# A change to a kernel

A Trainium2 kernel in Tile. Each change is traced through the code before it is run; then its result is given, and at the end why.

## The inputs

From the reference program:

~~~python
D_MODEL = 1024
BATCH = 1
SEQ = 512
DEPTH = 2
D_FF = 4 * D_MODEL
EPS = 1e-6
NEG_BIG = -1e30
M_HEADS = 4
M_DIM = D_MODEL // 16
M_WIDTH = M_HEADS * M_DIM
M_CONV = 4
M_CHUNK = 128
A_HEADS = 4
A_DIM = D_MODEL // 16
A_WIDTH = A_HEADS * 2 * A_DIM
ROT_DIM = A_DIM // 4
ROPE_THETA = 500000.0
Q_BLOCK = 128
H_HEADS = 4
H_DK = D_MODEL // 16
H_DV = D_MODEL // 16
H_WIDTH = H_HEADS * H_DV
H_CHUNK = 64
D_MIX = M_WIDTH + A_WIDTH + H_WIDTH
M_COLS = 4 * M_WIDTH + 2 * M_HEADS
A_COLS = 3 * A_WIDTH
H_COLS = 4 * H_WIDTH
D_IN = M_COLS + A_COLS + H_COLS
kernel_name = 'hymba_style_mlstm_diffattn_hgrn2'
_drawn_inputs = setup_inputs
def setup_inputs(seed: int = 0) -> dict:
    key = jax.random.key(seed)
    ks = jax.random.split(key, 20)
    f32 = jnp.float32
    nrm = lambda k, shp, s: jax.random.normal(k, shp, f32) * s
    f_bias = jnp.broadcast_to(jnp.linspace(3.0, 6.0, M_HEADS, dtype=f32), (DEPTH, M_HEADS))
    mlstm_gate_b = jnp.stack([nrm(ks[4], (DEPTH, M_HEADS), 0.1), f_bias + nrm(ks[5], (DEPTH, M_HEADS), 0.1)], axis=1)
    return {
        'x': jax.random.normal(ks[0], (BATCH, SEQ, D_MODEL), f32),
        'norm1_g': 1.0 + nrm(ks[1], (DEPTH, D_MODEL), 0.02),
        'w_in': nrm(ks[2], (DEPTH, D_MODEL, D_IN), D_MODEL ** -0.5),
        'mlstm_conv_w': nrm(ks[3], (DEPTH, M_CONV, 2 * M_WIDTH), M_CONV ** -0.5),
        'mlstm_gate_b': mlstm_gate_b,
        'mlstm_norm_g': 1.0 + nrm(ks[6], (DEPTH, M_DIM), 0.02),
        'diff_q_norm_g': 1.0 + nrm(ks[7], (DEPTH, A_DIM), 0.02),
        'diff_k_norm_g': 1.0 + nrm(ks[8], (DEPTH, A_DIM), 0.02),
        'diff_lambda': nrm(ks[9], (DEPTH, 4, A_DIM), 0.1),
        'diff_subln_g': 1.0 + nrm(ks[10], (DEPTH, 2 * A_DIM), 0.02),
        'hgrn_lb_param': nrm(ks[11], (DEPTH, H_HEADS * H_DK), 1.0),
        'hgrn_norm_g': 1.0 + nrm(ks[12], (DEPTH, H_DV), 0.02),
        'w_out': nrm(ks[13], (DEPTH, D_MIX, D_MODEL), D_MIX ** -0.5),
        'norm2_g': 1.0 + nrm(ks[14], (DEPTH, D_MODEL), 0.02),
        'w_up': nrm(ks[15], (DEPTH, D_MODEL, D_FF), D_MODEL ** -0.5),
        'w_down': nrm(ks[16], (DEPTH, D_FF, D_MODEL), D_FF ** -0.5),
    }
def setup_inputs(seed=0):
    import zlib
    import numpy as np
    out = dict(_drawn_inputs(seed))
    spreads = {}
    factors = {'mlstm_norm_g': 8.0,
     'diff_q_norm_g': 4.968,
     'diff_k_norm_g': 4.705,
     'diff_subln_g': 4.471,
     'hgrn_lb_param': 3.101,
     'hgrn_norm_g': 8.0}
    for name, (base, spread) in spreads.items():
        noise = np.random.default_rng([zlib.crc32(name.encode()), seed]).standard_normal(out[name].shape)
        drawn = base * np.exp(spread * noise) if base else spread * noise
        out[name] = __import__('jax').numpy.asarray(drawn.astype(out[name].dtype))
    for name, factor in factors.items():
        out[name] = (out[name] * factor).astype(out[name].dtype)
    return out
~~~

## The kernel

This version passes the check below. Parts that the changes do not touch are left out, as marked.

~~~python
import math
from contextlib import ExitStack
import concourse.bass as bass
import concourse.tile as tile
from concourse import mybir
from concourse._compat import with_exitstack
F32 = mybir.dt.float32
F32R = mybir.dt.float32r
U8 = mybir.dt.uint8
AF = mybir.ActivationFunctionType
ALU = mybir.AluOpType
AX = mybir.AxisListType
P = 128
D = 1024
T = 512
NT = T // P
KT = D // P
DEPTH = 2
DFF = 4 * D
EPS = 1e-6
NEG = -1e30
LEVELS = (1, 2, 4, 8, 16, 32, 64)
C_IDENT, C_TRI, C_UM, C_NM, C_BO, C_COS, C_SIN = 0, 128, 256, 384, 896, 898, 930
C_N = 962
S4 = 1024
WP = 1056
WARM = 2
RB = 3
COLS = dict(mq=0, mk=256, mv=512, mo=768, aq=1032, ak=1544, av=2056, hq=2568, hf=2824, hi=3080)
def const_arrays():
    import numpy as np
    c = np.zeros((P, C_N), np.float32)
    r = np.arange(P)
    c[:, C_IDENT:C_IDENT + P] = np.eye(P)
    c[:, C_TRI:C_TRI + P] = r[:, None] <= r[None, :]
    c[:, C_UM:C_UM + P] = np.where(r[:, None] <= r[None, :], 0.0, -NEG)
    c[:, C_NM + 384:C_NM + 512] = np.where(r[None, :] <= r[:, None], 0.0, NEG)
    c[:64, C_BO] = 1.0
    c[64:, C_BO + 1] = 1.0
    half = 8
    inv = (np.float32(500000.0) ** (-np.arange(half, dtype=np.float32) / np.float32(half))).astype(np.float32)
    ang = (np.arange(T, dtype=np.float32)[:, None] * inv[None, :]).astype(np.float32)
    for base, f in ((C_COS, np.cos), (C_SIN, np.sin)):
        tab = f(ang.astype(np.float64)).astype(np.float32).reshape(NT, P, half)
        c[:, base:base + NT * half] = tab.transpose(1, 0, 2).reshape(P, NT * half)
    m = np.zeros((P, len(LEVELS), 64), np.float32)
    for li, n in enumerate(LEVELS):
        blk = np.arange(64) // n
        m[:, li] = ((r[:, None] // n) == 2 * blk[None, :])
    return c, m
@with_exitstack
def hybrid_kernel(ctx, tc, x, norm1_g, w_in, conv_w, gate_b, mlstm_g, qn_g, kn_g, lam_v, subln_g,
                  lb_param, hgrn_g, w_out, norm2_g, w_up, w_down, cst, msk, out):
    nc = tc.nc
    nc.scalar.preload_act_table_set('natural_log_exp_and_others')
    pool = ctx.enter_context(tc.tile_pool(name="main", bufs=1))
    pp = ctx.enter_context(tc.tile_pool(name="ps", bufs=1, space=bass.MemoryType.PSUM))
    uid = [0]
    def sb(shape, tag, dt=F32, bufs=1):
        uid[0] += 1
        return pool.tile(shape, dt, name=f"{tag}_{uid[0]}", tag=tag, bufs=bufs)
    def ps(tag):
        uid[0] += 1
        return pp.tile([P, 512], F32, name=f"p{tag}_{uid[0]}", tag=tag, bufs={"mm": 4, "hx": 1, "ax": 2, "pv": 1}[tag])
    act = nc.scalar.activation
    V = nc.vector
    mm = nc.tensor.matmul
    xs = [pool.tile([P, D], F32, name=f"x{i}", tag=f"x{i}") for i in range(NT)]
    cs = pool.tile([P, C_N], F32, name="cst", tag="cst")
    big = pool.tile([P, 15 * S4], F32, name="big", tag="big")
    def view(v, shape):
        if len(shape) == 1:
            return v
        names = "abcd"[:len(shape)]
        kw = {k: d for k, d in zip(names[1:], shape[1:])}
        return v.rearrange(f"p ({' '.join(names)}) -> p {' '.join(names)}", **kw)
    def slab(a, n, shape=None, off=0):
        return view(big[:, a * S4 + off:a * S4 + off + n], shape or (n,))
    def pair(tag, dt=F32):
        return sb([P, 2 * S4], tag, dt)
    with tc.high_priority():
        nc.sync.dma_start(out=cs[:, 0:P], in_=cst[:, 0:P])
        for a in range(2):
            nc.sync.dma_start(out=xs[0][:, a * 512:(a + 1) * 512], in_=x[0, 0:P, a * 512:(a + 1) * 512])
        warm = slab(14, 512)
        V.memset(warm, 0.0)
        wp = ps("pv")
        for _ in range(WARM):
            mm(wp, warm[:, 0:P], warm, start=True, stop=True)
    def load_x(i):
        nc.sync.dma_start(out=xs[i], in_=x[0, i * P:(i + 1) * P, :])
    mk = pool.tile([P, len(LEVELS), 64], U8, name="msk", tag="msk")
    ident = cs[:, C_IDENT:C_IDENT + P]
# ... lines 94 to 97 left out
    sel = pool.tile([P, 4], F32R, name="sel", tag="sel")
    def bc(ap, n):
        return ap.unsqueeze(len(ap.shape)).broadcast_to(list(ap.shape) + [n])
    def rep(ap, n):
        return ap.unsqueeze(1).broadcast_to([ap.shape[0], n] + list(ap.shape[1:]))
    def flat(t):
        names = "abcd"[:len(t.shape) - 1]
        return t if len(names) == 1 else t.rearrange(f"p {' '.join(names)} -> p ({' '.join(names)})")
    def rsqrt_mean(ss, n, width):
        v = sb([P, width], f"rv{width}", bufs=4 - width // 8)
        y = sb([P, width], f"ry{width}", bufs=4 - width // 8)
        t = sb([P, width], f"rt{width}", bufs=4 - width // 8)
        V.tensor_scalar(v, ss, 1.0 / n, EPS, op0=ALU.mult, op1=ALU.add)
        act(t, v, AF.Ln)
        act(y, t, AF.Exp, scale=-0.5)
        V.tensor_mul(t, y, y)
        V.tensor_mul(t, t, v)
        V.tensor_scalar(t, t, -0.5, 1.5, op0=ALU.mult, op1=ALU.add)
        V.tensor_mul(y, y, t)
        return y
    def sigmoid(dst, src, neg=-1.0):
        act(dst, src, AF.Exp, scale=neg)
        act(dst, dst, AF.Ln, bias=1.0)
        act(dst, dst, AF.Exp, scale=-1.0)
    def load_params(l):
        R = 25
        rows = sb([R, P], "r2", bufs=RB)
        q = nc.sync
        q.dma_start(out=rows[0:16], in_=conv_w[l].rearrange("j (c p) -> (j c) p", p=P))
# ... lines 127 to 137 left out
        def finish():
            pt = ps("hx")
# ... lines 140 to 151 left out
            for w in range(2):
# ... lines 153 to 157 left out
                V.tensor_mul(tb[:, 3], sin, rep(g1, NT))
                tabs.append(tb)
            V.tensor_mul(lv[:, 0], lv[:, 0], lv[:, 1])
            V.tensor_mul(lv[:, 1], lv[:, 2], lv[:, 3])
# ... lines 162 to 166 left out
            V.tensor_scalar(nlam, nlam, -lambda_init, 0.0, op0=ALU.add, op1=ALU.add)
            sm = sb([P, DEPTH, 2], "lbsm", bufs=2)
            lr = pc[:, 21:25].rearrange("p (d c) -> p d c", c=2)
            mx = sb([P, 2], "lbmx")
            V.tensor_max(mx, lr[:, 0], lr[:, 1])
            V.tensor_sub(sm, lr, rep(mx, DEPTH))
            act(sm, sm, AF.Exp)
            V.tensor_add(mx, sm[:, 0], sm[:, 1])
            V.reciprocal(mx, mx)
            V.tensor_mul(sm, sm, rep(mx, DEPTH))
            lb = sb([P, 2, 2], "lb", bufs=2)
            V.tensor_copy(lb[:, 0], sm[:, 0])
            for d in range(1, l + 1):
                V.tensor_add(lb[:, 0], lb[:, 0], sm[:, d])
            V.tensor_sub(lb[:, 0], lb[:, 0], sm[:, 0])
            V.tensor_scalar(lb[:, 1], lb[:, 0], -1.0, 1.0, op0=ALU.mult, op1=ALU.add)
            return dict(pc=pc, tabs=tabs, nlam=nlam, lb=lb, gb=gb)
        return finish
    gcols = {}
    def load_gains(l):
        rows = sb([2 * KT, P], "r2", bufs=RB)
        for a, g in enumerate((norm1_g, norm2_g)):
            nc.scalar.dma_start(out=rows[a * KT:(a + 1) * KT], in_=g[l].rearrange("(k p) -> k p", p=P))
        pt = ps("hx")
        nc.tensor.transpose(pt[:, 0:2 * KT], rows, ident[0:2 * KT, 0:2 * KT])
        gcols[l] = sb([P, 2 * KT], "gcol", bufs=2)
        V.tensor_copy(gcols[l], pt[:, 0:2 * KT])
    def panel(src, n, gain, prio=None, queue=nc.sync):
        w = src.shape[0] // P * n
        raw = sb([P, WP], "wraw", bufs=2)
        hi = sb([P, WP], "whi", F32R, bufs=3)
        lo = sb([P, WP], "wlo", F32R, bufs=3)
        def v3(t):
            return t[:, 0:w].rearrange("p (k n) -> p k n", n=n)
        with tc.high_priority(prio):
            queue.dma_start(out=v3(raw), in_=src.rearrange("(k p) n -> p k n", p=P))
            if gain is None:
                for a in range(0, w, w // 2):
                    ch = slice(a, a + w // 2)
                    nc.scalar.copy(hi[:, ch], raw[:, ch])
                    V.tensor_sub(lo[:, ch], raw[:, ch], hi[:, ch].bitcast(F32))
            else:
                l, c0 = gain
                for k in range(w // n):
                    ch = slice(k * n, (k + 1) * n)
                    g = gcols[l][:, c0 + k:c0 + k + 1]
                    act(hi[:, ch], raw[:, ch], AF.Copy, scale=g)
                    V.scalar_tensor_tensor(lo[:, ch], raw[:, ch], g, hi[:, ch].bitcast(F32),
                                           op0=ALU.mult, op1=ALU.subtract)
        return v3(hi), v3(lo)
    def nat_mm(pt, n, sh, sl, wh, wl, kts, first, last):
        nk = len(kts)
        for j, (a, b) in enumerate(kts):
            mm(pt[:, :n], sh(a), wh[:, b], start=first and j == 0, stop=False)
            mm(pt[:, :n], sh(a), wl[:, b], start=False, stop=False)
            mm(pt[:, :n], sl(a), wh[:, b], start=False, stop=last and j == nk - 1)
    def t_mm(pt, wh, wl, c, hh, hl, tok, first, last):
        col = slice(c * P, (c + 1) * P)
        for k in range(4):
            mm(pt, wh[:, k, col], hh[:, k, tok], start=first and k == 0, stop=False)
            mm(pt, wh[:, k, col], hl[:, k, tok], start=False, stop=False)
            mm(pt, wl[:, k, col], hh[:, k, tok], start=False, stop=last and k == 3)
    def by_tok(t, i):
        return lambda k: t[k // 4][:, k % 4, i * P:(i + 1) * P]
    def by_tile(t, i):
        return lambda k: t[:, i, k]
    def mean_sq(i, ss, scratch, a):
        c = slice(a * 512, a * 512 + 512)
        act(scratch, xs[i][:, c], AF.Square, accum_out=ss[:, a:a + 1])
        if a == 0:
            return None
        v = sb([P, 1], "nv", bufs=4)
        V.tensor_scalar(v, ss[:, 0:1], ss[:, 1:2], 1.0 / D, op0=ALU.add, op1=ALU.mult)
        V.tensor_scalar(v, v, EPS, 0.0, op0=ALU.add, op1=ALU.add)
        return v
    def rsqrt(y, v):
        t = sb([P, 1], "nt", bufs=4)
        act(t, v, AF.Ln)
        act(y, t, AF.Exp, scale=-0.5)
        V.tensor_scalar(t, y, y, v, op0=ALU.mult, op1=ALU.mult)
        V.tensor_scalar(t, t, -0.5, 1.5, op0=ALU.mult, op1=ALU.add)
        V.tensor_mul(y, y, t)
    def split_T(i, hh, hl, a):
        pt = ps("ax")
        for k in range(4):
            nc.tensor.transpose(pt[:, k * P:(k + 1) * P], xs[i][:, (a * 4 + k) * P:(a * 4 + k + 1) * P], ident)
        pv = pt.rearrange("p (k t) -> p k t", k=4)
        dh = hh[a][:, :, i * P:(i + 1) * P]
        nc.scalar.copy(dh, pv)
        V.tensor_sub(hl[a][:, :, i * P:(i + 1) * P], pv, dh.bitcast(F32))
    def hgrn_levels(st):
        q, f, k = st["q"], st["f"], st["k"]
        DG = slab(0, 2 * S4, (2, 8, P))
        yc, yd = st["yc"], st["yd"]
        qts = [view(yc[:, S4:], (2, 512)), view(yd[:, S4:], (2, 512))]
        E, at = {1: f}, 0
        for m in (2, 4, 8, 16, 32, 64, P):
            n = T // m
            E[m] = view(yd[:, at:at + 2 * n], (2, n))
            at += 2 * n
        def half(t, w, m):
            return flat(t).rearrange("p (b w m) -> p b w m", w=2, m=m)[:, :, w]
        def ends(m, w):
            return flat(E[m]).rearrange("p (b w) -> p b w", w=2)[:, :, w]
        def pads(n):
            for g in range(2):
                rw = slice(g * 64, g * 64 + 64)
                nc.scalar.copy(qts[n % 2][rw, g].rearrange("p (b m) -> p b m", m=LEVELS[n]), half(q, 1, LEVELS[n])[rw])
        def first():
            for b in range(2):
                nc.gpsimd.memset(qts[b][64:128, 0], 0.0)
                nc.gpsimd.memset(qts[b][0:64, 1], 0.0)
            qk = slab(7, S4, (2, T))
            V.tensor_mul(qk, q, k)
            V.tensor_mul(q, q, f)
            pads(0)
            dp = ps("hx")
            for p in range(2):
                for j in range(NT):
                    c = (p * 4 + j) * 2
                    mm(dp[:, c:c + 2], qk[:, p, j * P:(j + 1) * P], bones, start=True, stop=True)
            dd = sb([P, 2, 8], "mgt")
            V.tensor_copy(flat(dd), dp[:, 0:16])
# ... lines 290 to 293 left out
        def level(n):
            def go():
                m = LEVELS[n]
                for p in range(2):
                    pt = ps(("hx", "ax")[p])
                    for j in range(NT):
                        mm(pt[:, j * P:(j + 1) * P], k[:, p, j * P:(j + 1) * P],
                           qts[n % 2][:, :, p * 256 + j * 64:p * 256 + (j + 1) * 64], start=True, stop=True)
                    dst = DG[:, p].rearrange("p r (b w m) -> p r b w m", w=2, m=m)[:, :, :, 1]
                    V.copy_predicated(dst, rep(mk[:, n].rearrange("p (b m) -> p b m", m=m), 8),
                                      pt.rearrange("p (r b m) -> p r b m", r=8, m=m))
# ... lines 305 to 309 left out
        kT = [slab(2, 512, (4, P), off=512 * a) for a in range(2)]
        k0, q3 = (slab(3, 2 * P, (2, P), off=2 * P * a) for a in range(2))
        def far():
            for p in range(2):
                V.tensor_scalar(k0[:, p], k[:, p, 0:P], E[P][:, p, 1:2], 0.0, op0=ALU.mult, op1=ALU.add)
                V.tensor_scalar(q3[:, p], q[:, p, 3 * P:], E[P][:, p, 2:3], 0.0, op0=ALU.mult, op1=ALU.add)
            for a in range(2):
                pt = ps(("hx", "ax")[a])
                for p in range(2):
                    tiles = (k[:, p, 0:P], k[:, p, 2 * P:3 * P]) if a == 0 else (k0[:, p], k[:, p, P:2 * P])
                    for i, t in enumerate(tiles):
                        nc.tensor.transpose(pt[:, (2 * p + i) * P:(2 * p + i + 1) * P], t, ident)
                nc.scalar.copy(flat(kT[a]), pt)
        st["blocks"] = DG, kT, q3
        first()
        steps.extend([level(n) for n in range(len(LEVELS))] + [far])
    def hgrn_out(st, mixH):
        DG, (k128, k256), q3 = st["blocks"]
        q, v, sg = st["q"], st["hv"], st["sg"]
        states = slab(4, 768, (6, P))
        nc.gpsimd.memset(states, 0.0)
        for n, base in ((4, 0), (2, 4)):
            pt = ps("hx")
# ... lines 333 to 345 left out
        ss = sb([P, NT, 4], "hss")
        sq = view(st["yd"][:, 0:S4], (NT, 256))
        for j in range(NT):
            po = ps("hx")
# ... lines 350 to 368 left out
    def mlstm_gates(st):
# ... lines 370 to 372 left out
        t1 = sb([P, NT, 4], "mg1")
        t2 = sb([P, NT, 4], "mg2")
# ... lines 375 to 377 left out
        act(t1, t1, AF.Exp, scale=-1.0)
        act(lf, t1, AF.Ln, bias=1.0)
# ... lines 380 to 382 left out
        V.tensor_scalar(t2, fg, 0.0, 0.0, op0=ALU.min, op1=ALU.add)
# ... lines 384 to 388 left out
        fp = ps("hx")
        mm(fp[:, 0:16], tri, flat(lf), start=True, stop=False)
        mm(fp[:, 0:16], tri[:, P - 1:P].broadcast_to([P, P]), flat(pf), start=False, stop=True)
        F = sb([P, NT, 4], "mF")
# ... lines 393 to 395 left out
        tp = ps("hx")
        for j in range(NT):
            nc.tensor.transpose(tp[0:4, j * P:(j + 1) * P], c[:, j], ident)
        rows = [st["yc"][0:4, S4:S4 + T], st["yc"][0:4, S4 + T:]]
# ... lines 400 to 405 left out
        M = rows[cur]
# ... lines 407 to 410 left out
        np_ = ps("hx")
# ... lines 412 to 415 left out
        act(em, em, AF.Exp, scale=-1.0)
# ... lines 417 to 424 left out
        return dict(c=c, M=M2, em=em, we=we)
    def mlstm_conv(st, prm):
        raw, cv = st["raw"], st["cv"]
        w = prm["pc"]
        for c in range(4):
            def wt(j):
                return w[:, j * 4 + c:j * 4 + c + 1]
            V.tensor_scalar(cv[:, c], raw[:, c], wt(3), 0.0, op0=ALU.mult, op1=ALU.add)
# ... lines 433 to 445 left out
    def mlstm(st, gs, mixM, done):
# ... lines 447 to 450 left out
        C = slab(7, 260, (2, 130))
        far = slab(7, 520, (2, 2, 2, 65), off=260)
        nc.gpsimd.memset(C, 0.0)
        pt = ps("ax")
# ... lines 455 to 460 left out
        pt = ps("hx")
# ... lines 462 to 470 left out
            pt = ps("hx")
# ... lines 472 to 475 left out
        off = (0, 256, 384, 640)
        ss = sb([P, NT, 4], "mss")
        for h in range(4):
            g, t = h % 2, h // 2
            mb = ps("ax")
# ... lines 481 to 483 left out
            PT = slab(0, 768, off=768 * (h % 2))
# ... lines 485 to 491 left out
                sp = ps(("hx", "ax")[j % 2])
                mm(sp[:, 0:n], kz[:, g, t, j * P:(j + 1) * P], cv[:, t, j * P:j * P + n], start=True, stop=True)
                V.tensor_mul(PT[:, off[j]:off[j] + n], sp[:, 0:n], PT[:, off[j]:off[j] + n])
            po = ps("pv")
# ... lines 496 to 515 left out
        with tc.high_priority():
            y = rsqrt_mean(flat(ss), 64, 16)
            for i in range(NT):
# ... lines 519 to 521 left out
                done(i)
    def qk_tile(pt, i, r, tab, raw):
        with tc.high_priority():
            act(flat(raw), pt, AF.Copy, scale=r)
# ... lines 526 to 535 left out
        V.tensor_add(x2, t[:, 2], t[:, 3])
    def k_turn(raw, dst, gcol):
        tp = ps("ax")
        rf = flat(raw)
        for h in range(4):
            nc.tensor.transpose(tp[:, h * P:(h + 1) * P], rf[:, h * P:(h + 1) * P], ident)
        act(dst, tp.rearrange("p (h t) -> p h t", h=4), AF.Copy, scale=gcol)
    def attention(st, prm):
        kT, qn, qz, v = st["kT"], st["q_nat"], st["qz"], st["av"]
        tiles = {}
# ... lines 546 to 548 left out
        def q_turn(i, a):
            tp = ps("hx")
            rf = qn[:, i].rearrange("p g d -> p (g d)")
            for h in range(2):
                cols = slice((2 * a + h) * P, (2 * a + h + 1) * P)
                nc.tensor.transpose(tp[:, h * P:(h + 1) * P], rf[:, cols], ident)
            tv = tp[:, 0:2 * P].rearrange("p (h t) -> p h t", h=2)
            for c in range(2):
                rw = slice(c * 64, c * 64 + 64)
                act(qz[rw, a, :, c], tv[rw], AF.Copy, scale=prm["pc"][rw, 18:19])
# ... lines 559 to 561 left out
                tiles[i] = (ps("pv"), sb([P, 4, 2], "als", bufs=2), sb([P, 4, 2], "anm", bufs=2))
# ... lines 563 to 565 left out
                sp = ps("ax")
# ... lines 567 to 580 left out
            tp = ps("ax")
# ... lines 582 to 604 left out
        q_turn(0, 1)
        mixed = None
        for u, unit in enumerate(units):
            if u + 1 < len(units):
                scores(*units[u + 1])
                i, h = units[u + 1]
                if h % 2 and i + 1 < NT:
                    q_turn(i + 1, h // 2)
            turn = values(*unit)
            if mixed:
                mixed()
            mixed = turn
        late.append(mixed)
    def mix_T(src, nb, dh, dl, gcol, tag="hx"):
        tp = ps(tag)
        for b in range(nb):
            nc.tensor.transpose(tp[:, b * P:(b + 1) * P], src[:, b * P:(b + 1) * P], ident)
        tv = tp[:, 0:nb * P].rearrange("p (b t) -> p b t", b=nb)
        act(dh, tv, AF.Copy, scale=gcol)
        V.scalar_tensor_tensor(dl, tv, gcol, dh.bitcast(F32), op0=ALU.mult, op1=ALU.subtract)
    jobs = []
    prms = {}
    layers = []
    late = []
    steps = []
    def add_layer(l):
        S = {}
        layers.append(S)
        tags = [("h0", "h1", "h2", "h3"), ("ya", "yb", "yc", "yd")]
        HT, YT = tags[l % 2], tags[1 - l % 2]
        Y = dict(zip(("ya", "yb", "yc", "yd"), YT))
        def norm1(i, cols):
            if i == 0 and cols.start == 0:
                S["hh"] = [sb([P, 4, T], y, F32R) for y in HT[0:2]]
                S["hl"] = [sb([P, 4, T], y, F32R) for y in HT[2:4]]
                S["ss"] = sb([P, NT, 2], "nss", bufs=2)
                S["r"] = sb([P, NT], "nr", bufs=2)
                S["nr"] = sb([P, NT], "nnr", bufs=2)
            a = cols.start // 512
            with tc.high_priority():
                split_T(i, S["hh"], S["hl"], a)
        def norm1_scale(i, cols):
            a = cols.start // 512
            v = mean_sq(i, S["ss"][:, i], slab(8 + i, 512, off=512 * a), a)
            if a == 1:
                r = S["r"][:, i:i + 1]
                rsqrt(r, v)
                V.tensor_scalar(S["nr"][:, i:i + 1], r, -1.0, 0.0, op0=ALU.mult, op1=ALU.add)
        S["norm1"] = norm1, norm1_scale
        def rows_R():
            S["R"] = sb([P, T], "R")
            pt = ps("hx")
            for i in range(NT):
                mm(pt[:, i * P:(i + 1) * P], S["r"][:, i:i + 1].broadcast_to([P, P]), ident, start=True, stop=True)
            V.tensor_copy(S["R"], pt)
        def start(l=l):
            if l == 0:
                for n, f in enumerate(S["norm1"]):
                    for i in range(NT):
                        for c in range(0, D, 512):
                            if n == 0:
                                f(i, slice(c, c + 512))
                            else:
                                late.append(lambda f=f, i=i, c=c: f(i, slice(c, c + 512)))
            if l == 0:
                prms[0] = prms[0]()
            S["prm"] = prms[l]
            late.append(rows_R)
            for y in ("ya", "yb", "yc", "yd"):
                S[y] = pair(Y[y])
            for n, y, a in (("q", "ya", 0), ("f", "ya", 1), ("k", "yb", 1)):
                S[n] = view(S[y][:, a * S4:(a + 1) * S4], (2, T))
            S["hv"] = slab(5, S4, (NT, 256))
            S["sg"] = slab(6, S4, (NT, 256))
            S["mixH"] = slab(7, S4, (NT, 256))
            S["kT"] = view(pair("kT"), (4, T))
            S["q_nat"] = slab(8, 2 * S4, (NT, 8, 64))
            S["kz"] = slab(8, 2 * S4, (2, 2, T))
            S["qz"] = view(S["ya"][:, S4:2 * S4], (2, 2, 2, P))
            S["av"] = slab(10, 2 * S4, (4, T))
            S["raw"] = slab(0, 2 * S4, (4, T))
            S["cv"] = slab(3, 2 * S4, (4, T))
            S["osig"] = view(S["yc"][:, 0:S4], (NT, 256))
            S["mixM"] = slab(6, S4, (NT, 256))
            S["vx"] = view(S["yd"][:, 0:1040], (NT, 4, 65))
        def mix_operands(name, tags, nk):
            if len(tags) == 1:
                t = pair(tags[0], F32R)
                S[name] = [view(t[:, a * S4:(a + 1) * S4], (NT, nk, P)) for a in (0, 1)]
            else:
                S[name] = [view(pair(t, F32R), (NT, nk, P)) for t in tags]
        def nat_group(c0, n, evac, first=None, after=None):
            pts = {}
            npan = KT * n // 1024 if n == 512 else 2
            kk = KT // npan
            for a in range(npan):
                def go(w, a=a):
                    if a == 0 and first:
                        first()
                    for i in range(NT):
                        if a == 0:
                            pts[i] = ps("mm")
                        nat_mm(pts[i], n, by_tok(S["hh"], i), by_tok(S["hl"], i), *w,
                               [(a * kk + k, k) for k in range(kk)], a == 0, a == npan - 1)
                        if a == npan - 1:
                            evac(pts[i], i)
                    if a == npan - 1 and after:
                        after()
                jobs.append((w_in[l, a * kk * P:(a + 1) * kk * P, c0:c0 + n], n, (l, a * kk), go))
        def t_group(w, g0, c0, hs, evac, halves=1, after=None):
            pts = {}
            for a in range(2):
                def go(wt, a=a):
                    hh, hl = hs()
                    for th in range(halves):
                        tok = slice(th * T // halves, (th + 1) * T // halves)
                        for c in range(2):
                            if a == 0:
                                pts[c, th] = ps("mm")
                            pt = pts[c, th][:, 0:T // halves]
                            t_mm(pt, *wt, c, hh[a], hl[a], tok, a == 0, a == 1)
                            if a == 1:
                                evac(pt, c, tok)
                    if a == 1 and after:
                        after()
                jobs.append((w[l, a * 512:(a + 1) * 512, c0:c0 + 256], 256, (l, g0 + 4 * a), go))
        def t_panel(c0, evac, after=None):
            t_group(w_in, 0, c0, lambda: (S["hh"], S["hl"]), evac, 1, after)
        def ev_hihg(pt, i):
            with tc.high_priority():
                r = S["r"][:, i:i + 1]
                act(S["hv"][:, i], pt[:, 0:256], AF.Copy, scale=r)
                sigmoid(S["sg"][:, i], pt[:, 256:512], S["nr"][:, i:i + 1])
                V.scalar_tensor_tensor(S["sg"][:, i], pt[:, 256:512], r, S["sg"][:, i], op0=ALU.mult, op1=ALU.mult)
        def ev_hq(pt, c, _):
            if l == 0 and c == 0:
                V.tensor_add(sel, ident[:, 0:4], ident[:, 32:36])
                mf = slab(13, len(LEVELS) * 64, (len(LEVELS), 64))
                nc.sync.dma_start(out=mf, in_=msk)
                V.tensor_copy(mk, mf)
            with tc.high_priority():
                V.tensor_mul(pt, pt, S["R"])
                sigmoid(S["q"][:, c], pt)
                V.tensor_mul(S["q"][:, c], S["q"][:, c], pt)
        def ev_hf(pt, c, _):
            lb = S["prm"]["lb"]
            with tc.high_priority():
                V.tensor_mul(pt, pt, S["R"])
                sigmoid(S["f"][:, c], pt)
                sigmoid(S["k"][:, c], pt, 1.0)
                V.tensor_scalar(S["f"][:, c], S["f"][:, c], lb[:, 1, c:c + 1], lb[:, 0, c:c + 1], op0=ALU.mult, op1=ALU.add)
                V.tensor_scalar(S["k"][:, c], S["k"][:, c], lb[:, 1, c:c + 1], 0.0, op0=ALU.mult, op1=ALU.add)
        def first_mo():
            S["gt"] = sb([P, NT, 8], "mgt")
        def ev_mo(pt, i):
            with tc.high_priority():
                V.scalar_tensor_tensor(S["gt"][:, i], pt[:, 256:264], S["r"][:, i:i + 1], S["prm"]["gb"],
                                       op0=ALU.mult, op1=ALU.add)
                sigmoid(S["osig"][:, i], pt[:, 0:256], S["nr"][:, i:i + 1])
            if i == NT - 1:
                S["gs"] = mlstm_gates(S)
        def ev_mv(pt, i):
            with tc.high_priority():
                act(S["vx"][:, i, :, 0:64], pt[:, 0:256].rearrange("p (h d) -> p h d", d=64), AF.Copy,
                    scale=S["r"][:, i:i + 1])
            if i == NT - 1:
                nc.gpsimd.memset(S["vx"][:, :, :, 64:65], 1.0)
                pc = S["prm"]["pc"]
                mix_operands("mM", ("kT",), 2)
                mlstm(S, S["gs"], S["mixM"],
                      lambda t: mix_T(S["mixM"][:, t], 2, S["mM"][0][:, t], S["mM"][1][:, t], pc[:, 16:17], ("hx", "ax")[t % 2]))
        def mix_H():
            mix_operands("mH", (YT[0],), 2)
            for t in range(NT):
                mix_T(S["mixH"][:, t], 2, S["mH"][0][:, t], S["mH"][1][:, t], S["prm"]["pc"][:, 17:18])
        def ev_mqk(base):
            def f(pt, c, _):
                with tc.high_priority():
                    V.tensor_mul(S["raw"][:, base + c], pt, S["R"])
            return f
        def ev_ak(pt, i):
            raw = sb([P, 8, 64], "r2", bufs=RB)
            qk_tile(pt, i, S["r"][:, i:i + 1], S["prm"]["tabs"][1], raw)
            late.append(lambda: k_turn(raw, S["kT"][:, :, i * P:(i + 1) * P], S["prm"]["pc"][:, 19:20]))
        def ev_aq(pt, i):
            qk_tile(pt, i, S["r"][:, i:i + 1], S["prm"]["tabs"][0], S["q_nat"][:, i])
            if i == NT - 1:
                mix_operands("mA", (YT[1], "mA"), 4)
                attention(S, S["prm"])
        def ev_av(pt, i):
            with tc.high_priority():
                act(S["av"][:, i], pt, AF.Copy, scale=S["r"][:, i:i + 1])
# ... lines 797 to 805 left out
        nat_group(COLS["mv"], 256, ev_mv)
        def nat_rows(w, r0, st, done):
            held = []
            def go(wt):
                held.append(wt)
                if len(held) < 2:
                    return
                for i in range(NT):
                    hi, lo = st(i)
                    for hf in range(2):
                        cols = slice(hf * 512, hf * 512 + 512)
                        pt = ps("mm")
                        nat_mm(pt, 512, hi, lo, *held[hf], [(0, 0), (1, 1)], True, True)
                        with tc.high_priority():
                            V.tensor_add(xs[i][:, cols], xs[i][:, cols], pt)
                        done(i, cols)
            for c0 in (0, 512):
                jobs.append((w[l, r0:r0 + 256, c0:c0 + 512], 512, None, go))
        def nat_pair(w, r0, nk, st, n, add, done):
            kk = 1024 // n
            for c0 in range(0, D, n):
                pts = {}
                for a in range(0, nk, kk):
                    def go(wt, a=a, c0=c0, pts=pts):
                        for i in range(NT):
                            hi, lo = st(i)
                            for hf in range(n // 512):
                                cw = slice(hf * 512, hf * 512 + 512)
                                if a == 0:
                                    pts[i, hf] = ps("mm")
                                nat_mm(pts[i, hf], 512, hi, lo, wt[0][:, :, cw], wt[1][:, :, cw],
                                       [(a + k, k) for k in range(kk)], a == 0, a + kk == nk)
                                if a + kk == nk:
                                    cols = slice(c0 + hf * 512, c0 + hf * 512 + 512)
                                    with tc.high_priority():
                                        add(i, cols, pts[i, hf])
                                    done(i, cols)
                    jobs.append((w[l, r0 + a * P:r0 + (a + kk) * P, c0:c0 + n], n, None, go))
        def add_rows(i, cols, pt):
            V.tensor_add(xs[i][:, cols], xs[i][:, cols], pt)
        def add_scaled(i, cols, pt):
            V.scalar_tensor_tensor(xs[i][:, cols], pt, S["r2"][:, i:i + 1], xs[i][:, cols], op0=ALU.mult, op1=ALU.add)
        def norm2(i, cols):
            if i == 0 and cols.start == 0:
                ys = [view(pair(y, F32R), (4, T)) for y in YT]
                S["h2"] = ys[0:2], ys[2:4]
                S["ss"] = sb([P, NT, 2], "nss", bufs=2)
                S["r2"] = sb([P, NT], "nr", bufs=2)
            a = cols.start // 512
            with tc.high_priority():
                split_T(i, *S["h2"], a)
            v = mean_sq(i, S["ss"][:, i], slab(8 + i, 512, off=512 * a), a)
            if a == 1:
                V.reciprocal(S["r2"][:, i:i + 1], v)
        def none(i, cols):
            pass
        def st_of(name):
            return lambda i: (by_tile(S[name][0], i), by_tile(S[name][1], i))
        nat_pair(w_out, 768, 2, st_of("mH"), 512, add_rows, none)
        nat_pair(w_out, 256, 4, st_of("mA"), 512, add_rows, none)
        nat_rows(w_out, 0, st_of("mM"), norm2)
        NG = DFF // 512
        def up_group(g):
            def ev(base):
                def f(pt, c, tok):
                    if g == 4 and base + c == 0 and l + 1 < DEPTH:
                        load_gains(l + 1)
                        prms[l + 1] = load_params(l + 1)()
                    if g == 0 and base + c == 0 and tok.start == 0:
                        S["ah"] = [sb([P, 4, T], y, F32R) for y in HT[0:2]]
                        S["al"] = [sb([P, 4, T], y, F32R) for y in HT[2:4]]
                    r = slab(0, T, off=T * c)[:, tok]
                    q = slab(1, T, off=T * c)[:, tok]
                    ah, al = S["ah"][g % 2][:, base + c, tok], S["al"][g % 2][:, base + c, tok]
                    act(r, pt, AF.Relu)
                    V.tensor_mul(q, r, r)
                    nc.scalar.copy(ah, q)
                    V.tensor_sub(al, q, ah.bitcast(F32))
                return f
            for a in range(2):
                t_group(w_up, KT, g * 512 + a * 256, lambda: S["h2"], ev(2 * a), 2 if g == 0 else 1)
        def down_group(g):
            def st(i):
                return tuple((lambda k, t=t[g % 2]: t[:, k, i * P:(i + 1) * P]) for t in (S["ah"], S["al"]))
            def done(i, cols):
                if g < NG - 1:
                    return
                if l + 1 < DEPTH:
                    for f in layers[l + 1]["norm1"]:
                        f(i, cols)
                else:
                    nc.sync.dma_start(out=out[0, i * P:(i + 1) * P, cols], in_=xs[i][:, cols])
            nat_pair(w_down, g * 512, 4, st, 512, add_scaled, done)
        up_group(0)
        for g in range(NG):
            if g + 1 < NG:
                up_group(g + 1)
            down_group(g)
    for l in range(DEPTH):
        add_layer(l)
    AHEAD = 2
    pend = []
    load_gains(0)
    for n in range(AHEAD):
        pend.append(panel(*jobs[n][:3], 0, (nc.scalar, nc.sync)[n]))
        load_x(n + 1)
    load_x(3)
    prms[0] = load_params(0)
    nc.sync.dma_start(out=cs[:, P:], in_=cst[:, P:])
    for n, job in enumerate(jobs):
        if n + AHEAD < len(jobs):
            pend.append(panel(*jobs[n + AHEAD][:3]))
        due = len(late)
        job[3](pend.pop(0))
        for f in late[:due]:
            f()
        del late[:due]
        if steps:
            steps.pop(0)()
_INS = ['x', 'norm1_g', 'w_in', 'mlstm_conv_w', 'mlstm_gate_b', 'mlstm_norm_g', 'diff_q_norm_g', 'diff_k_norm_g',
        'diff_lambda', 'diff_subln_g', 'hgrn_lb_param', 'hgrn_norm_g', 'w_out', 'norm2_g', 'w_up', 'w_down']
_OUTS = [((1, 512, 1024), 'float32')]
def kernel(**inputs):
    import numpy as _np
    import concourse.bacc as _bacc
    import concourse.tile as _tile
    from concourse import mybir as _mybir
    from concourse.bass_utils import run_bass_kernel_spmd as _run
    nc = _bacc.Bacc("TRN2", target_bir_lowering=False, num_devices=1)
    arrays, args = {}, []
    full = {n: inputs[n] for n in _INS}
    full['cst'], full['msk'] = const_arrays()
    for name, val in full.items():
        a = _np.ascontiguousarray(val)
        arrays[f"in_{name}_dram"] = a
        args.append(nc.dram_tensor(f"in_{name}_dram", a.shape, _mybir.dt.from_np(a.dtype), kind="ExternalInput").ap())
    for i, (shape, dtype) in enumerate(_OUTS):
        dt = _mybir.dt.from_np(_np.dtype(dtype))
        args.append(nc.dram_tensor(f"out_{i}_dram", shape, dt, kind="ExternalOutput").ap())
    with _tile.TileContext(nc) as tc:
        hybrid_kernel(tc, *args)
    r = _run(nc, [arrays], core_ids=[0])
    got = tuple(r.results[0][f"out_{i}_dram"] for i in range(len(_OUTS)))
    return got[0]
~~~

## The check

Each version is built for the chip and then run in the instruction-level simulator with its race detector on. The run must end, and the outputs must be finite and agree with the reference within bounds. A version can fail by a data race, a semaphore race, a deadlock, NaN or inf, wrong values, a read of memory that it has not written, or a refusal by the build. The simulator fills memory that was never written with NaN and refuses most reads of bytes that still belong to an earlier tile. Tile gives a tile its slot at its first write; tiles of one tag take their slots in the order in which the code first writes them, while other ready work may be reordered; a deadlock over slots is found when the kernel is built.

## Change 1, to the kernel above

~~~diff
--- before.py
+++ after.py
@@ -25,6 +25,7 @@
 S4 = 1024
 WP = 1056
 WARM = 2
+ORDER = ("duduuduuduu", "uuduudududu", "uuuduuduudd")
 RB = 3
 COLS = dict(mq=0, mk=256, mv=512, mo=768, aq=1032, ak=1544, av=2056, hq=2568, hf=2824, hi=3080)
 def const_arrays():
@@ -67,7 +68,8 @@
     mm = nc.tensor.matmul
     xs = [pool.tile([P, D], F32, name=f"x{i}", tag=f"x{i}") for i in range(NT)]
     cs = pool.tile([P, C_N], F32, name="cst", tag="cst")
-    big = pool.tile([P, 15 * S4], F32, name="big", tag="big")
+    big = pool.tile([P, 9 * S4], F32, name="big", tag="big")
+    mid = []
     def view(v, shape):
         if len(shape) == 1:
             return v
@@ -75,7 +77,10 @@
         kw = {k: d for k, d in zip(names[1:], shape[1:])}
         return v.rearrange(f"p ({' '.join(names)}) -> p {' '.join(names)}", **kw)
     def slab(a, n, shape=None, off=0):
-        return view(big[:, a * S4 + off:a * S4 + off + n], shape or (n,))
+        area, a = (mid[-1], a - 7) if 7 <= a < 13 else (big, a - 6 if a >= 13 else a)
+        return view(area[:, a * S4 + off:a * S4 + off + n], shape or (n,))
+    def middle(dt=F32):
+        return sb([P, 6 * S4], "mid", dt)
     def pair(tag, dt=F32):
         return sb([P, 2 * S4], tag, dt)
     with tc.high_priority():
@@ -191,6 +196,25 @@
         nc.tensor.transpose(pt[:, 0:2 * KT], rows, ident[0:2 * KT, 0:2 * KT])
         gcols[l] = sb([P, 2 * KT], "gcol", bufs=2)
         V.tensor_copy(gcols[l], pt[:, 0:2 * KT])
+    def halves(hi, lo, raw, w):
+        for a in range(0, w, w // 2):
+            ch = slice(a, a + w // 2)
+            nc.scalar.copy(hi[:, ch], raw[:, ch])
+            V.tensor_sub(lo[:, ch], raw[:, ch], hi[:, ch].bitcast(F32))
+    def block_panel(raw, fresh, add):
+        hi = sb([P, WP], "whi", F32R, bufs=3)
+        lo = sb([P, WP], "wlo", F32R, bufs=3)
+        def v3(t):
+            return t[:, 0:S4].rearrange("p (k n) -> p k n", n=256)
+        def rows(b):
+            return b.rearrange("(k p) n -> p k n", p=P)
+        with tc.high_priority():
+            if fresh is not None:
+                nc.sync.dma_start(out=v3(raw), in_=rows(fresh))
+            for b in add:
+                nc.gpsimd.dma_start(out=v3(raw), in_=rows(b), accum_op=ALU.add)
+            halves(hi, lo, raw, S4)
+        return v3(hi), v3(lo)
     def panel(src, n, gain, prio=None, queue=nc.sync):
         w = src.shape[0] // P * n
         raw = sb([P, WP], "wraw", bufs=2)
@@ -201,10 +225,7 @@
         with tc.high_priority(prio):
             queue.dma_start(out=v3(raw), in_=src.rearrange("(k p) n -> p k n", p=P))
             if gain is None:
-                for a in range(0, w, w // 2):
-                    ch = slice(a, a + w // 2)
-                    nc.scalar.copy(hi[:, ch], raw[:, ch])
-                    V.tensor_sub(lo[:, ch], raw[:, ch], hi[:, ch].bitcast(F32))
+                halves(hi, lo, raw, w)
             else:
                 l, c0 = gain
                 for k in range(w // n):
@@ -246,7 +267,7 @@
         V.tensor_scalar(t, y, y, v, op0=ALU.mult, op1=ALU.mult)
         V.tensor_scalar(t, t, -0.5, 1.5, op0=ALU.mult, op1=ALU.add)
         V.tensor_mul(y, y, t)
-    def split_T(i, hh, hl, a):
+    def split_T(i, hh, hl, a, z=None):
         pt = ps("ax")
         for k in range(4):
             nc.tensor.transpose(pt[:, k * P:(k + 1) * P], xs[i][:, (a * 4 + k) * P:(a * 4 + k + 1) * P], ident)
@@ -254,6 +275,8 @@
         dh = hh[a][:, :, i * P:(i + 1) * P]
         nc.scalar.copy(dh, pv)
         V.tensor_sub(hl[a][:, :, i * P:(i + 1) * P], pv, dh.bitcast(F32))
+        if z is not None:
+            nc.scalar.copy(z[:, a * 4:(a + 1) * 4, i * P:(i + 1) * P], pv)
     def hgrn_levels(st):
         q, f, k = st["q"], st["f"], st["k"]
         DG = slab(0, 2 * S4, (2, 8, P))
@@ -645,7 +668,7 @@
                 split_T(i, S["hh"], S["hl"], a)
         def norm1_scale(i, cols):
             a = cols.start // 512
-            v = mean_sq(i, S["ss"][:, i], slab(8 + i, 512, off=512 * a), a)
+            v = mean_sq(i, S["ss"][:, i], slab(13, 512, off=512 * a), a)
             if a == 1:
                 r = S["r"][:, i:i + 1]
                 rsqrt(r, v)
@@ -672,6 +695,7 @@
             late.append(rows_R)
             for y in ("ya", "yb", "yc", "yd"):
                 S[y] = pair(Y[y])
+            mid.append(middle())
             for n, y, a in (("q", "ya", 0), ("f", "ya", 1), ("k", "yb", 1)):
                 S[n] = view(S[y][:, a * S4:(a + 1) * S4], (2, T))
             S["hv"] = slab(5, S4, (NT, 256))
@@ -849,14 +873,56 @@
             if i == 0 and cols.start == 0:
                 ys = [view(pair(y, F32R), (4, T)) for y in YT]
                 S["h2"] = ys[0:2], ys[2:4]
+                S["z"] = slab(2, 4 * S4, (KT, T))
                 S["ss"] = sb([P, NT, 2], "nss", bufs=2)
                 S["r2"] = sb([P, NT], "nr", bufs=2)
+                S["r"] = sb([P, NT], "nnr", bufs=2)
             a = cols.start // 512
             with tc.high_priority():
-                split_T(i, *S["h2"], a)
-            v = mean_sq(i, S["ss"][:, i], slab(8 + i, 512, off=512 * a), a)
+                split_T(i, *S["h2"], a, S["z"])
+            v = mean_sq(i, S["ss"][:, i], slab(13, 512, off=512 * a), a)
             if a == 1:
                 V.reciprocal(S["r2"][:, i:i + 1], v)
+                rsqrt(S["r"][:, i:i + 1], v)
+                if i == NT - 1:
+                    steps.extend(blocks())
+        def blocks():
+            z = S["z"]
+            b11, b12 = z[:, 0:4, 0:256], z[:, 0:4, 256:]
+            b21, b22 = z[:, 4:8, 0:256], z[:, 4:8, 256:]
+            x = slab(6, S4, (4, 256))
+            F = S["F"] = {}
+            def put(name, src, place):
+                if place == 4:
+                    S["mid"] = middle(F32R)
+                t = pair(YT[place], F32R) if place < 4 else S["mid"][:, (place - 4) * 2 * S4:(place - 3) * 2 * S4]
+                hi, lo = (view(t[:, a * S4:(a + 1) * S4], (4, 256)) for a in (0, 1))
+                for k in (0, 2):
+                    nc.scalar.copy(hi[:, k:k + 2], src[:, k:k + 2])
+                    V.tensor_sub(lo[:, k:k + 2], src[:, k:k + 2], hi[:, k:k + 2].bitcast(F32))
+                F[name] = hi, lo
+            def scale(k0):
+                if k0 == 0:
+                    rows_R()
+                for k in range(k0, k0 + 4):
+                    V.scalar_tensor_tensor(z[:, k], z[:, k], gcols[l][:, KT + k:KT + k + 1], S["R"],
+                                           op0=ALU.mult, op1=ALU.mult)
+            def s2():
+                put("b11", b11, 4)
+                V.tensor_sub(x, b11, b12)
+            def s3():
+                put("t1", x, 5)
+                V.tensor_sub(b12, b12, b22)
+            def s5():
+                put("t3", b12, 1)
+            def s6():
+                V.tensor_add(x, x, b22)
+                put("t2", x, 6)
+            def s8():
+                V.tensor_sub(x, b21, x)
+                put("t4", x, 2)
+            return [lambda: scale(0), lambda: scale(4), s2, s3, lambda: put("b21", b21, 0), s5, s6, s8,
+                    lambda: put("b22", b22, 3)]
         def none(i, cols):
             pass
         def st_of(name):
@@ -865,25 +931,84 @@
         nat_pair(w_out, 256, 4, st_of("mA"), 512, add_rows, none)
         nat_rows(w_out, 0, st_of("mM"), norm2)
         NG = DFF // 512
-        def up_group(g):
+        def relu2(src, r, q, ah, al):
+            act(r, src, AF.Relu)
+            act(q, r, AF.Square)
+            nc.scalar.copy(ah, q)
+            V.tensor_sub(al, q, ah.bitcast(F32))
+        def up_first():
             def ev(base):
                 def f(pt, c, tok):
-                    if g == 4 and base + c == 0 and l + 1 < DEPTH:
-                        load_gains(l + 1)
-                        prms[l + 1] = load_params(l + 1)()
-                    if g == 0 and base + c == 0 and tok.start == 0:
+                    if base + c == 0 and tok.start == 0:
                         S["ah"] = [sb([P, 4, T], y, F32R) for y in HT[0:2]]
                         S["al"] = [sb([P, 4, T], y, F32R) for y in HT[2:4]]
-                    r = slab(0, T, off=T * c)[:, tok]
-                    q = slab(1, T, off=T * c)[:, tok]
-                    ah, al = S["ah"][g % 2][:, base + c, tok], S["al"][g % 2][:, base + c, tok]
-                    act(r, pt, AF.Relu)
-                    V.tensor_mul(q, r, r)
-                    nc.scalar.copy(ah, q)
-                    V.tensor_sub(al, q, ah.bitcast(F32))
+                    relu2(pt, slab(0, T, off=T * c)[:, tok], slab(1, T, off=T * c)[:, tok],
+                          S["ah"][0][:, base + c, tok], S["al"][0][:, base + c, tok])
                 return f
             for a in range(2):
-                t_group(w_up, KT, g * 512 + a * 256, lambda: S["h2"], ev(2 * a), 2 if g == 0 else 1)
+                t_group(w_up, KT, a * 256, lambda: S["h2"], ev(2 * a), 2)
+        def up_group(g):
+            c0 = g * 512
+            w = {(i, j): w_up[l, (j - 1) * 512:j * 512, c0 + (i - 1) * 256:c0 + i * 256]
+                 for i in (1, 2) for j in (1, 2)}
+            st = {}
+            tmp = [slab(13 + n // 2, 512, off=512 * (n % 2)) for n in range(4)]
+            def raw(tag):
+                if "raw_" + tag not in S:
+                    S["raw_" + tag] = pair(tag)
+                return S["raw_" + tag][:, g % 2 * S4:(g % 2 + 1) * S4]
+            def in_ring():
+                return sb([P, WP], "wraw", bufs=2)
+            def product(wt, name, tag):
+                pt = ps(tag)
+                wh, wl = wt
+                hh, hl = S["F"][name]
+                for c in range(2):
+                    col = slice(c * P, (c + 1) * P)
+                    dst = pt[:, c * 256:(c + 1) * 256]
+                    for k in range(4):
+                        mm(dst, wh[:, k, col], hh[:, k], start=k == 0, stop=False)
+                        mm(dst, wh[:, k, col], hl[:, k], start=False, stop=False)
+                        mm(dst, wl[:, k, col], hh[:, k], start=False, stop=k == 3)
+                return pt
+            def put(src, i, j):
+                n = 2 * i + j
+                tok = slice(j * 256, (j + 1) * 256)
+                def two(v):
+                    return v.rearrange("p (c t) -> p c t", c=2)
+                relu2(two(src), two(slab(0, 512, off=512 * (n % 2))), two(slab(1, 512, off=512 * (n % 2))),
+                      S["ah"][g % 2][:, 2 * i:2 * i + 2, tok], S["al"][g % 2][:, 2 * i:2 * i + 2, tok])
+            def p1(wt):
+                nc.scalar.copy(tmp[0], product(wt, "b11", "hx"))
+            def p5(wt):
+                st["5"] = product(wt, "t1", "ax")
+            def p2(wt):
+                V.tensor_add(tmp[3], product(wt, "b21", "pv"), tmp[0])
+                put(tmp[3], 0, 0)
+            def p7(wt):
+                st["7"] = product(wt, "t3", "ax")
+            def p6(wt):
+                V.tensor_sub(tmp[1], product(wt, "t2", "hx"), tmp[0])
+                V.tensor_add(tmp[2], st["7"], tmp[1])
+                V.tensor_sub(tmp[0], tmp[2], st["5"])
+                V.tensor_sub(tmp[3], st["5"], tmp[1])
+                put(tmp[0], 1, 1)
+            def p4(wt):
+                if g == 4 and l + 1 < DEPTH:
+                    load_gains(l + 1)
+                    prms[l + 1] = load_params(l + 1)()
+                V.tensor_add(tmp[2], product(wt, "t4", "pv"), tmp[2])
+                put(tmp[2], 1, 0)
+            def p3(wt):
+                V.tensor_add(tmp[3], product(wt, "b22", "ax"), tmp[3])
+                put(tmp[3], 0, 1)
+            return [((lambda: block_panel(raw("mA"), w[1, 1], [])), p1),
+                    ((lambda: block_panel(raw("kT"), w[2, 1], [w[2, 2]])), p5),
+                    ((lambda: block_panel(in_ring(), w[1, 2], [])), p2),
+                    ((lambda: block_panel(raw("mA"), None, [w[2, 1]])), p7),
+                    ((lambda: block_panel(raw("kT"), None, [w[1, 1]])), p6),
+                    ((lambda: block_panel(in_ring(), w[2, 2], [])), p4),
+                    ((lambda: block_panel(raw("kT"), None, [w[1, 2]])), p3)]
         def down_group(g):
             def st(i):
                 return tuple((lambda k, t=t[g % 2]: t[:, k, i * P:(i + 1) * P]) for t in (S["ah"], S["al"]))
@@ -895,12 +1020,17 @@
                         f(i, cols)
                 else:
                     nc.sync.dma_start(out=out[0, i * P:(i + 1) * P, cols], in_=xs[i][:, cols])
-            nat_pair(w_down, g * 512, 4, st, 512, add_scaled, done)
-        up_group(0)
+            nat_pair(w_down, g * 512, 4, st, 512, add_rows if g else add_scaled, done)
+        up_first()
         for g in range(NG):
+            n = len(jobs)
+            down_group(g)
             if g + 1 < NG:
-                up_group(g + 1)
-            down_group(g)
+                down = jobs[n:]
+                del jobs[n:]
+                up = [(prep, None, None, go) for prep, go in up_group(g + 1)]
+                for s in ORDER[min(g, 1) if g + 2 < NG else 2]:
+                    jobs.append((up if s == "u" else down).pop(0))
     for l in range(DEPTH):
         add_layer(l)
     AHEAD = 2
@@ -914,7 +1044,8 @@
     nc.sync.dma_start(out=cs[:, P:], in_=cst[:, P:])
     for n, job in enumerate(jobs):
         if n + AHEAD < len(jobs):
-            pend.append(panel(*jobs[n + AHEAD][:3]))
+            src, w, gain, _ = jobs[n + AHEAD]
+            pend.append(src() if callable(src) else panel(src, w, gain))
         due = len(late)
         job[3](pend.pop(0))
         for f in late[:due]:
~~~

### Trace

1. Hunks in order.
- `ORDER`: interleave strings, u and d counts.
- `big` shrinks 15 to 9 slabs; slabs 7..12 map to `mid[-1]`, tag "mid" (6*S4, bufs 1); slabs 13, 14 map to `big` 7, 8.
- `halves`, `block_panel`: sync DMA plus gpsimd DMA with `accum_op=ALU.add`; tags "whi", "wlo".
- `split_T` also copies PSUM to `z`.
- `norm1_scale`, `norm2` scratch moves to slab 13.
- `start` appends a "mid" tile.
- `norm2`: `z` = slabs 2..5, new `S["r"]` ("nnr"), `steps.extend(blocks())`.
- `blocks`: scales `z`, writes seven operands into YT tags and a second "mid" tile.
- `relu2`, `up_first`, `up_group`: seven products, raw buffers in "mA", "kT", "wraw"; PSUM "hx", "ax", "pv".
- `down_group` uses `add_rows` for g>0; job interleave; main loop calls `src()`.

2. SBUF, bytes per partition. xs 16384; cst 3848; big 36864; mid 24576; eight h/y tags 65536; kT, mA 16384; wraw, whi, wlo 8×4224 = 33792; R 2048. big+mid = 61440, equal to the old 15×4096. No tag grows; space closes.

3. Index maps. `slab(8, 2*S4)` gives mid 1024..3072, `slab(10, 2*S4)` 3072..5120, within 6144. `slab(14,512)` gives big 8192..8704; `tmp[3]` = 8704..9216, the end of big. `z` = big 2048..6144, `x` 6144..7168. Does any slab 7..12 call come before `mid.append`? `warm` and the norm scratch use 13/14; `S["mixH"]` follows the append. In bounds.

4. ORDER counts. "duduuduuduu": 7 u, 4 d. "uuduudududu": u at 0,1,3,4,6,8,10, 4 d. "uuuduuduudd": 7 u, 4 d. `nat_pair` with n=512, nk=4, kk=2 gives 2×2 = 4 jobs. No pop from an empty list.

5. Timing of `S["F"]`. The second `nat_rows` job J runs `norm2`, creates `F`, and pops step 1 (`scale(0)`). `up_first` has four jobs: steps scale(4), s2 (b11), s3 (t1), b21. Then d: s5 (t3); u=p1 reads b11, then s6 (t2); d: s8 (t4); p5 reads t1, then b22; p2 reads b21; d; p7, p6; d; p4, p3. Every name is set first, provided `steps` holds no HGRN leftovers at J; where those steps are queued is in lines left out, with the w_out jobs between.

6. Slot order on YT tags. `put("b21", place 0)` is traced after the last `up_first` job, the last reader of `S["h2"]`; places 1, 2, 3 come later. Tile waits for release; no cycle. "mid" F32R tile follows mixer tile, last read by `mlstm`. Layer 1 `start` re-takes "mid" after p3 of group 7. Layer 1 norm1 writes HT = ya..yd in `done` of g=7; F's last reader is p3 of group 7, traced in the g=6 block. Layer 1 `start` takes Y = h0..h3 after `ah`, `al` end. Closed.

7. Raw tags. Prefetch traces `pair("mA")` at the first d, long after the mA readers in w_out; `pair("kT")` after mM's readers in `nat_rows`. `S` is per layer, so layer 1 takes new tiles. "mA" half g%2: fresh w11, later add w21. "kT": fresh w21, adds w22, w11, w12. Each is fresh-written under the same tile before an add. The Trainium skill, page "DMA: Bandwidth & Descriptors", says accumulation is GpSimd-only and needs a wait on the earlier DMA; both DMAs name one tile, so Tile orders them, and the add waits for `halves` reading the earlier contents.

8. Algebra. Let A_ij = w[i,j]ᵀ, C_ij = A_i1 B_1j + A_i2 B_2j. t1 = b11−b12; t3 = b12−b22 (in place, after x read b12); t2 = b11−b12+b22; t4 = b21−t2.
P1 = A11 b11; P5 = (A21+A22) t1; P2 = A12 b21; P7 = (A11+A21) t3; P6 = (A21+A22+A11) t2; P4 = A22 t4; P3 = (all four) b22.
- C11 = P2+P1: `put(tmp[3],0,0)`, correct.
- tmp1 = P6−P1 = (A21+A22)t2 + A11(b22−b12).
- tmp2 = P7+tmp1 = A21(b12−b22) + (A21+A22)t2 = A21 b11 + A22 t2.
- tmp0 = tmp2−P5 = A21 b12 + A22 b22 = C22; `put(tmp[0],1,1)`.
- P4+tmp2 = A21 b11 + A22 b21 = C21; `put(...,1,0)`.
- tmp3 = P5−tmp1 = −(A21+A22)b22 + A11 b12 − A11 b22; plus P3 gives A11 b12 + A12 b22 = C12; `put(...,0,1)`.
All four match. `pt` layout (c, t) matches `two` and `ah[:, 2i:2i+2, tok]`.

9. Scaling. `z` gets gain column `KT+k` and `R` from the new `S["r"]`=rsqrt(v); relu² then carries 1/v, so `add_rows` is right for g≥1. Group 0 keeps gain in `panel` and `add_scaled`. "nnr" bufs 2: nr(0), r(0), nr(1), r(1) alternate, earlier ones dead. `rows_R` takes a new "R"; mixer readers are finished. Layer 1's norm1 `S["r"]` is set before `start`, and its `rows_R` runs before norm2 overwrites the key. "gcol" bufs 2 holds both layers.

10. `ah` double buffer. Group g+1 writes `ah[(g+1)%2]` while down g reads `ah[g%2]`; down g−1 was traced in the previous block. Down g+1 follows p3. Closed.

11. PSUM. Banks 4+1+2+1 = 8, unchanged. `product` opens c=0 with start, ends it, then starts c=1 in the same bank. The Trainium skill, page "PSUM — Partial Sum Buffer", says a first matmul clears bits, not data; c=0 is finished, so its data stays. "ax" bufs 2: p5 and p7 hold both until p6; does anything ask for "ax" between? Down jobs use "mm"; `done` returns for g<7; steps use "hx" only in scale(0), earlier. p3's "ax" follows p6. At g=4, `load_gains` uses "hx" after p6's product is read. Each VectorE op has one PSUM input: `V.tensor_sub(tmp[1], product, tmp[0])`, `V.tensor_add(tmp[2], st["7"], tmp[1])`. In `split_T`, ScalarE and VectorE read one bank; Tile serialises them.

12. Ring tags. "whi" bufs 3 with two ahead: as before, one tile per job, read only by that job; `nat_rows` holding is unchanged. The `in_ring` "wraw" tiles are read 0..1024, all written. Interleaved "mm" tiles are written only by down jobs.

13. Scratch. Slab 13 is shared by `mean_sq` junk, `mf`, and tmp; tmp[0] is written in p1 before reads, tmp[1..3] written before reads; no `mean_sq` runs between p1 and p3. `z` overwrites hv/cv, dead after the mixer; `x` overwrites mixM after `mix_T`. Slabs 0, 1 are clear of `z`. Mixer code reading slabs 7..12 now sees a fresh tile per layer; the deciding lines in attention and mlstm are left out. Formerly slabs 8..11 were prewritten by norm scratch; printed lines write `q_nat`, `av` and memset `C`; the writer of `kz` is not printed.

14. Precision. Hi/lo splits remain; the Winograd sums add modest fp32 rounding. DMA adds are fp32 to fp32, no cast.

15. Weighing. No printed line yields a certain fault. Riskiest new access: the accumulating DMA into `raw("kT")`, closed by the earlier `nc.sync.dma_start(out=v3(raw), in_=rows(fresh))` on the same tile. Remaining risks: unprinted reads of the fresh "mid" tile, or rounding. The version is expected to pass.

Verdict before the run: it passes the check (chance of passing: 77 in 100).

### Result

The version passed the check. It also gave the right result on a Trainium2 chip.

## Why change 1 passed

A near version read memory that it had not written, or went out of bounds:

~~~text
RuntimeError: Attempt to read data for sbuf tensor mA_540_3562 (id: 332) accessed memory that's potentially conflicting with
  - mA_515_3324 (line 62, id: 313)
~~~

From that version to this one (the hunks that bear on the fault; 2 others are left out):

~~~diff
--- before.py
+++ after.py
@@ -953,15 +953,13 @@
                  for i in (1, 2) for j in (1, 2)}
             st = {}
-            tmp = [slab(13, 512), slab(13, 512, off=512), slab(14, 512)]
+            tmp = [slab(13 + n // 2, 512, off=512 * (n % 2)) for n in range(4)]
             def raw(tag):
-                if g == 1:
+                if "raw_" + tag not in S:
                     S["raw_" + tag] = pair(tag)
                 return S["raw_" + tag][:, g % 2 * S4:(g % 2 + 1) * S4]
             def in_ring():
                 return sb([P, WP], "wraw", bufs=2)
-            def product(wt, name, bank, tag=None):
-                if tag:
-                    st[bank] = ps(tag)
-                pt = st[bank]
+            def product(wt, name, tag):
+                pt = ps(tag)
                 wh, wl = wt
                 hh, hl = S["F"][name]
~~~

The most exposed new access is the accumulating load in `block_panel`, `nc.gpsimd.dma_start(out=v3(raw), in_=rows(b), accum_op=ALU.add)`, when `fresh` is `None`. The Trainium skill, page "DMA: Bandwidth & Descriptors", states that an accumulate reads its destination. So p7's call `block_panel(raw("mA"), None, [w[2, 1]])` needs the tile into which p1's call loaded `w[1, 1]`.

The line that ensures this is `if "raw_" + tag not in S:`. It creates one tile per tag and layer, and every later `raw(tag)` returns a half of it.

The near version had `if g == 1:`, which runs `pair(tag)` on every call in group 1, twice for "mA" and three times for "kT". The second "mA" tile has no fresh load, so its bytes still belong to the first.

The deciding rule is the check's: most reads of bytes that still belong to an earlier tile are refused, and the message shows that this one was. `mA_540_3562` is likely p7's tile and `mA_515_3324` likely p1's; the message names no instruction. The tag fits the job order, since p7 is the first call without `fresh`, ahead of p6's on "kT".

"mA" has one slot, so the bytes might have been right on a chip; no chip result is given for the near version. This version gave the right result on the chip.

The trace in hindsight. The forecast was right. Step 7 decided it: each raw buffer is "fresh-written under the same tile before an add". It never quoted the guard `if "raw_" + tag not in S:` that makes the tile the same, and step 15 named "kT" where the near version broke first on "mA".

Step 7 is false in "traces `pair("mA")` at the first d": with `AHEAD = 2` and p1 one job after the first d, it is traced at the last `up_first` job, still after the `w_out` readers.

Steps 5 and 13 rested on left-out lines (HGRN steps, mixer reads of "mid"). The pass settles both, and the rounding doubt of step 15.

To carry over. Where an accumulating DMA adds onto data loaded by an earlier job, follow the helper that returns the buffer through every call and confirm that it hands back the tile that took the first load, not a new tile of the same tag.
